# A change to a kernel

A Trainium2 kernel in raw Bass. Each change is traced through the code before it is run; then its result is given, and at the end why.

## The inputs

From the reference program:

~~~python
D_MODEL = 1024
BATCH = 1
SEQ = 256
DEPTH = 2
GRID_W = 64
CTX_LEN = 256
N_MIXERS = 3
D_FF = 4 * D_MODEL
DEEPNORM_ALPHA = (2 * DEPTH) ** 0.25
DEEPNORM_BETA = (8 * DEPTH) ** -0.25
LN_EPS = 1e-5
RMS_EPS = 1e-6
GLA_HEADS = 4
GLA_DK = D_MODEL // 2
GLA_DV = D_MODEL
GLA_HK = GLA_DK // GLA_HEADS
GLA_HV = GLA_DV // GLA_HEADS
GLA_RANK = 16
GLA_GATE_NORM = 16.0
GLA_CHUNK = 64
GLA_IN = 2 * GLA_DK + 2 * GLA_DV + 2 * GLA_RANK
SSD_DI = 2 * D_MODEL
SSD_HEADDIM = 64
SSD_HEADS = SSD_DI // SSD_HEADDIM
SSD_GROUPS = 8
SSD_REP = SSD_HEADS // SSD_GROUPS
SSD_STATE = 128
SSD_CONV = 5
SSD_CHUNK = 64
SSD_GN = SSD_GROUPS * SSD_STATE
SSD_CONV_DIM = SSD_DI + 2 * SSD_GN
SSD_IN = SSD_DI + SSD_CONV_DIM + 2 * SSD_HEADS
HY_ORDER = 2
HY_SHORT = 3
HY_EMB = 33
HY_FW = 64
HY_DECAY_TARGET = 1e-2
HY_FAST_DECAY = 0.3
HY_SLOW_DECAY = 1.5
HY_FILTER_GAIN = 0.05
HEAD_DIM = 64
ROPE_BASE = 10000.0
EPS = 1e-6
NEG_INF = -1e30
Q_BLOCK = 128
NA_HEADS = 8
NA_WIN_R = 8
NA_WIN_C = 16
def setup_inputs(seed=0):
    out = dict(first_inputs(seed))
    for name, value in second_inputs(seed + 1).items():
        if name != "x":
            out[name + "_2"] = value
    return out
def setup_inputs(seed=0):
    import zlib
    import numpy as np
    out = dict(_drawn_inputs(seed))
    spreads = {}
    factors = {'gla_b_a2': 5.122,
     'gla_norm': 8.0,
     'ssd_conv_b': 8.0,
     'ssd_d': 8.0,
     'ssd_norm': 8.0,
     'na_rpb_2': 8.0,
     'na_q_g_2': 8.0,
     'na_k_g_2': 8.0,
     'mla_cq_g_2': 8.0,
     'mla_ckv_g_2': 6.794,
     'mla_q_g_2': 8.0,
     'mla_k_g_2': 8.0,
     'diff_q_g_2': 8.0,
     'diff_k_g_2': 8.0,
     'diff_lk1_2': 5.045,
     'diff_lq2_2': 8.0,
     'diff_lk2_2': 3.063,
     'diff_subln_g_2': 3.768}
    for name, (base, spread) in spreads.items():
        noise = np.random.default_rng([zlib.crc32(name.encode()), seed]).standard_normal(out[name].shape)
        drawn = base * np.exp(spread * noise) if base else spread * noise
        out[name] = __import__('jax').numpy.asarray(drawn.astype(out[name].dtype))
    for name, factor in factors.items():
        out[name] = (out[name] * factor).astype(out[name].dtype)
    return out
~~~

## The kernel

This version passes the check below. Parts that the changes do not touch are left out, as marked.

~~~python
import math
from contextlib import ExitStack, contextmanager, nullcontext
import concourse.bass as bass
from concourse import mybir
from concourse.alu_op_type import AluOpType as ALU
F32 = mybir.dt.float32
F32R = mybir.dt.float32r
U8 = mybir.dt.uint8
ACT = mybir.ActivationFunctionType
AX_X = mybir.AxisListType.X
P = 128
D = 1024
KD = D // P
NCTX = 256
NLAT = 256
T = NCTX + NLAT
# ... lines 17 to 44 left out
FIRST = 3
# ... lines 46 to 58 left out
class Build:
# ... lines 60 to 75 left out
        self.phases = {}
# ... lines 77 to 81 left out
    def sem(self, name):
        name = SHARED.get(name, name)
        if name not in self.sems:
            self.sems[name] = self.ctx.enter_context(self.nc.semaphore(name))
            self.total[name] = self.base[name] = 0
        return self.sems[name]
    def tick(self, name, by=1):
        sem = self.sem(name)
        self.total[SHARED.get(name, name)] += by * self.times
        return sem
    def nth(self, name, n):
        self.sem(name)
        return self.base[SHARED.get(name, name)] + n
# ... lines 95 to 130 left out
        self.phases[phase] = (first, len(sources), t0, len(self.tiles) - t0)
# ... lines 132 to 137 left out
        self.phases[phase] = (len(self.slots), 0, g, 1)
# ... lines 139 to 163 left out
    def round_weights(self, act, upto):
        upto = min(upto, len(self.slots) - 1)
        for n in range(self.next_split["act"], upto + 1):
            if self.slots[n][3]:
                if self.round_nth[n] > RING:
                    name, count = self.split_release[self.round_nth[n] - 1 - RING]
                    act.wait_ge(self.sem(name), count)
                act.wait_ge(*self.weights_in(n))
                act.activation(self.part(self.whi_r, n), self.slot(n), ACT.Copy)\
                    .then_inc(self.tick("weights_rounded"), 1)
        self.next_split["act"] = max(self.next_split["act"], upto + 1)
# ... lines 175 to 184 left out
    def passes(self, n, cols, parts):
        hi, lo = self.part(self.whi_r, n), self.part(self.wlo_r, n)
        out = []
        for k in range(self.slots[n][1]):
            xh, xl = parts(k)
            out += [(hi[:, k, cols], xh), (hi[:, k, cols], xl), (lo[:, k, cols], xh)]
        return out
    def passes_by_token(self, n, parts):
        hi, lo = self.part(self.whi_r, n), self.part(self.wlo_r, n)
        out = []
        for k in range(self.slots[n][1]):
            xh, xl = parts(k)
            out += [(xh, hi[:, k, :]), (xl, hi[:, k, :]), (xh, lo[:, k, :])]
        return out
    def input(self, cols):
        return lambda k: (self.UH_r[:, k, cols[0]:cols[1]], self.UL_r[:, k, cols[0]:cols[1]])
    def evacuated(self, g):
        _, engine, nth = self.tiles[g]
# ... lines 203 to 220 left out
    def first_products(self, pe, n, g, cols, beside=None):
# ... lines 222 to 224 left out
        for k in range(KD):
# ... lines 226 to 228 left out
            for j, (a, e) in enumerate(cols):
                hi, lo = self.part(self.whi_r, n + j)[:, k, :], self.part(self.wlo_r, n + j)[:, k, :]
                xh, xl = self.input((a, e))(k)
                for i, (l, r) in enumerate(((hi, xh), (hi, xl), (lo, xh))):
# ... lines 233 to 236 left out
    def part_products(self, pe, n, g, cols, ks, start, stop):
        for k in ks:
            if not start:
                pe.wait_ge(self.sem("input_split"), self.nth("input_split", k + 1))
            for j in range(FIRST):
# ... lines 242 to 244 left out
                hi, lo = self.part(self.whi_r, n + j)[:, k, :], self.part(self.wlo_r, n + j)[:, k, :]
                xh, xl = self.input(cols)(k)
                for i, (l, r) in enumerate(((hi, xh), (hi, xl), (lo, xh))):
# ... lines 248 to 263 left out
    def first_products_by_token(self, pe, phase):
        s0, _, t0, _ = self.phases[phase]
        for s in range(VS):
            n = s0 + s
            hi, lo = self.part(self.whi_r, n), self.part(self.wlo_r, n)
            pe.wait_ge(*self.weights_split(n))
            for i in range(VK):
                k = s * VK + i
                pe.wait_ge(self.sem("input_split"), self.nth("input_split", k + 1))
                for j in range(TT):
                    xh, xl = self.tokens(k, j)
                    self.product(pe, t0 + j, lambda x: x, [(xh, hi[:, i, :]), (xl, hi[:, i, :]), (xh, lo[:, i, :])],
                                 first=k == 0, last=k == KD - 1, frees=i == VK - 1 and j == TT - 1)
    def tokens(self, k, j):
        return self.UH_r[:, k, j * P:(j + 1) * P], self.UL_r[:, k, j * P:(j + 1) * P]
    def sb(self, stack, name, shape, dt=F32):
        self.names[name] = self.names.get(name, -1) + 1
        if self.names[name]:
            name += f"_{self.names[name]}"
        return stack.enter_context(self.nc.sbuf_tensor(name, shape, dt))
def run_lengths(width, step):
    return [(a, min(a + step, width)) for a in range(0, width, step)]
def build(nc, d, out, dump=None, until=99):
    ctx = ExitStack()
    with ctx:
# ... lines 289 to 316 left out
        with ExitStack() as late:
            input_parts(b, late, False)
# ... lines 319 to 336 left out
def make_plan(b):
# ... lines 338 to 365 left out
    feature_major("gla_out", d["gla_w_out"][0], "dve", "dve")
# ... lines 367 to 423 left out
def ada_copy(b, act, phase, r, bank):
    g = b.phases[phase][2] + r
    before = ADA_ROUND[phase] + r
# ... lines 427 to 429 left out
    act.activation(b.ada_flat[:], b.psum[:, bank, :], ACT.Copy).then_inc(b.reads_out(g), 1)
# ... lines 431 to 458 left out
class VectorSums:
# ... lines 460 to 505 left out
    def copy_sums(self, act, g):
# ... lines 507 to 510 left out
        act.activation(b.ada_flat[:], b.psum[:, self.SUM, :], ACT.Copy).then_inc(b.tick("group_flat"), 1)
# ... lines 512 to 522 left out
    def copy_vector(self, act, g):
# ... lines 524 to 527 left out
        act.activation(b.ada_vec[:, 0:KD, :].rearrange("p (h t) v -> p h t v", h=2), self.turned(), ACT.Copy)\
            .then_inc(b.tick("group_copied"), 1)
    def finish(self, engine, g, copied):
# ... lines 531 to 540 left out
        at = where[1] + ((3 if blk else 6) * l + vec) * KD
        bias = b.cols[:, where[0], at:at + KD].rearrange("p (h t) -> p h t", h=2).unsqueeze(3).broadcast_to([P, 2, KD // 2, 2])
# ... lines 543 to 695 left out
def input_parts(b, st, raw=None):
    b.UH = b.sb(st, "input_hi", [P, KD, T])
    b.UL = b.sb(st, "input_lo", [P, KD, T])
    b.UH_r, b.UL_r = b.UH[:].bitcast(F32R), b.UL[:].bitcast(F32R)
    if raw is not False:
        b.raw = b.sb(st, "input_raw", [P, 2, T]) if raw is None else raw
# ... lines 702 to 713 left out
def round_input(b, act, k, seg):
    act.wait_ge(b.sem("modulated"), b.nth("modulated", k + 1))
    act.activation(b.UH_r[:, k, seg[0]:seg[1]], b.raw[:, k % 2, seg[0]:seg[1]], ACT.Copy)\
        .then_inc(b.tick("input_rounded"), 1)
def split_input(b, dve, k, seg):
    dve.wait_ge(b.sem("input_rounded"), b.nth("input_rounded", k + 1))
    dve.tensor_tensor(b.UL_r[:, k, seg[0]:seg[1]], b.raw[:, k % 2, seg[0]:seg[1]], b.UH[:, k, seg[0]:seg[1]],
# ... lines 721 to 737 left out
class LayerSums:
    SHIFT, SUM, SQUARES = 4, 5, 6
    RING = 4
    def __init__(self, b, st, l, gate, seg, g0, late, rate=None, sq=None, acc=None):
# ... lines 742 to 760 left out
    def tensor_last(self, pe):
# ... lines 762 to 772 left out
        add(self.SUM, self.tile(KD - 1), False).then_inc(b.tick("layer_summed"), 1)
        pe.wait_ge(b.sem("tile_squared"), b.nth("tile_squared", KD))
        add(self.SQUARES, self.sq[:, (KD - 1) % self.RING, :], False).then_inc(b.tick("layer_summed"), 1)
    def scalar(self, act, m):
        b = self.b
        if m == 0:
            act.wait_ge(b.sem("mean_spread"), b.nth("mean_spread", 1))
            act.activation(self.shift[:], b.psum[:, self.SHIFT, 0:self.n], ACT.Copy, scale=1.0 / P)\
# ... lines 781 to 823 left out
def layer_norm_stage(b, l, i, seg, dst, follow=None, room=None, bring=None):
# ... lines 825 to 829 left out
    w0 = (2 * l + i) * KD
    st = ExitStack()
    with st:
# ... lines 833 to 838 left out
        def wide(c):
            return b.cols[:, c[0], c[1] + w0:c[1] + w0 + KD].unsqueeze(2).broadcast_to([P, KD, 2])
        def tile(k):
            return b.H1[:, k, a:e]
        with b.stage() as block:
            @block.sync
            def _(sp):
# ... lines 846 to 849 left out
                else:
                    b.load(sp, q0 + FIRST - 1 + RAW)
# ... lines 852 to 875 left out
            def _(act):
# ... lines 877 to 884 left out
                for k in range(KD):
                    act.wait_ge(b.sem("scaled"), b.nth("scaled", k + 1))
# ... lines 887 to 893 left out
                    else:
                        act.activation(dst[:, k, a:e], tile(k), ACT.Identity, bias=column(b, C_LNB, w0 + k),
                                       scale=column(b, C_LNG, w0 + k)).then_inc(b.tick("layer_normed"), 1)
                        if k >= 2:
                            act.wait_ge(b.sem("square_added"), b.nth("square_added", k - 1))
                        act.activation(sq[:, k % 2, :], tile(k), ACT.Square, bias=column(b, C_LNB, w0 + k),
                                       scale=column(b, C_LNG, w0 + k)).then_inc(b.tick("norm_squared"), 1)
            @block.vector
            def _(dve):
                def centre(k):
                    dve.tensor_tensor(tile(k), tile(k), b.psum[:, MEAN, 0:n], ALU.subtract).then_inc(b.tick("centred"), 1)
                def scale(k):
                    dve.wait_ge(b.sem("centred"), b.nth("centred", k + 1))
                    dve.tensor_tensor(tile(k), tile(k), b.psum[:, RATE, 0:n], ALU.mult).then_inc(b.tick("scaled"), 1)
                mu, mm, var = (stat[:, j, 0:nt] for j in range(3))
                dve.wait_ge(b.sem("layer_summed"), b.nth("layer_summed", -1))
# ... lines 910 to 913 left out
                dve.wait_ge(b.sem("layer_summed"), b.nth("layer_summed", 0))
# ... lines 915 to 932 left out
                if follow:
                    split_input(b, dve, KD - 1, seg)
            @block.gpsimd
            def _(pool):
                if follow:
                    sh, sc = (0, KD) if follow[1] == 0 else (3 * KD, 4 * KD)
                    pool.wait_ge(b.sem("vectors_shifted"), b.all("vectors_shifted"))
                    pool.tensor_tensor(gains[:, 0], b.mod1[:, follow[0], sc:sc + KD, :], wide(C_LNG), ALU.mult)
                    pool.tensor_tensor(gains[:, 1], b.mod1[:, follow[0], sc:sc + KD, :], wide(C_LNB), ALU.mult)\
                        .then_inc(b.tick("gains_ready"), 1)
                    pool.wait_ge(b.sem("gains_ready"), b.nth("gains_ready", 1))
                    pool.tensor_tensor(gains[:, 1], gains[:, 1], b.mod1[:, follow[0], sh:sh + KD, :], ALU.add)\
                        .then_inc(b.tick("gains_ready"), 1)
                    b.split_weights(pool, "pool", follow[2] + RING - 1)
def finish_layer(b, l, seg, dst):
# ... lines 948 to 950 left out
    st = ExitStack()
    with st:
        second = l == 0
        if second:
            input_parts(b, st)
# ... lines 956 to 976 left out
        layer_norm_stage(b, l, 0, seg, b.H1, (l, 1, u0, t0, [seg] * FIRST), None, None if second else bring_tokens)
        with b.stage() as block:
# ... lines 979 to 1005 left out
            def _(pe):
# ... lines 1007 to 1014 left out
                for i in range(2):
                    for j in range(0 if i else FIRST, HT):
# ... lines 1017 to 1022 left out
                        if not second and i == 0 and FIRST <= j < FIRST + KD // 2:
                            turn_tokens(2 * (j - FIRST))
                            turn_tokens(2 * (j - FIRST) + 1)
# ... lines 1026 to 1046 left out
            def _(act):
                def round_hidden(i, j):
                    act.wait_ge(b.sem("squared"), b.nth("squared", i * HT + j + 1))
                    act.activation(hid_hi_r[:, j, :], hid[:, j % NH, :], ACT.Copy).then_inc(b.tick("hidden_rounded"), 1)
                def context(i, j):
                    if i == 0 and FIRST < j <= FIRST + KD // 2:
                        for k in range(2 * (j - FIRST - 1), 2 * (j - FIRST)):
                            act.wait_ge(b.sem("tile_turned"), b.nth("tile_turned", k + 1))
                            act.activation(b.H2[:, k, 0:NCTX], b.psum[:, 4 + k % 4, 0:NCTX], ACT.Copy)\
                                .then_inc(b.tick("tile_copied"), 1)
                    if i == 0 and FIRST < j <= FIRST + KD:
                        k = j - FIRST - 1
# ... lines 1059 to 1067 left out
                    if i and 1 <= j <= KD:
                        k = j - 1
                        act.wait_ge(b.sem("scaled"), b.nth("scaled", k + 1))
                        act.activation(b.UH_r[:, k, 0:NCTX], context_raw[:, k % 2, :], ACT.Identity, bias=b.mod2[:, 0, k, 1:2])\
                            .then_inc(b.tick("input_rounded"), 1)
# ... lines 1073 to 1104 left out
            def _(pool):
# ... lines 1106 to 1108 left out
                else:
                    b.split_weights(pool, "pool", n0 + FIRST - 1)
            @block.vector
            def _(dve):
# ... lines 1113 to 1116 left out
                def context(i, j):
                    if i == 0 and FIRST < j <= FIRST + KD:
                        k = j - FIRST - 1
# ... lines 1120 to 1130 left out
                    if i and 2 <= j <= KD + 1:
                        k = j - 2
                        dve.wait_ge(b.sem("input_rounded"), b.nth("input_rounded", k + 1))
                        dve.scalar_tensor_tensor(b.UL_r[:, k, 0:NCTX], context_raw[:, k % 2, :], b.mod2[:, 0, k, 1:2],
                                                 b.UH[:, k, 0:NCTX], ALU.add, ALU.subtract).then_inc(b.tick("input_split"), 1)
                    if i and j < KD:
                        if j >= 2:
                            dve.wait_ge(b.sem("input_split"), b.nth("input_split", j - 1))
                        dve.scalar_tensor_tensor(context_raw[:, j % 2, :], b.H2[:, j, 0:NCTX], b.mod2[:, 0, KD + j, 1:2],
                                                 context_rate[:], ALU.mult, ALU.mult).then_inc(b.tick("scaled"), 1)
# ... lines 1141 to 1159 left out
                            if second:
                                vectors.add(dve, HT + 2 * m)
                                vectors.add(dve, HT + 2 * m + 1)
                sums.vector(dve, (lambda m: m < 5 and [vectors.add(dve, 6 * KD + n) for n in range(2 * m - 2, 2 * m) if n >= 0])
                            if second else None)
    if dst is not None:
        layer_norm_stage(b, l, 1, seg, dst)
def gla_layer(b):
    st = ExitStack()
    with st:
        qk = b.sb(st, "gla_qk", [P, GH, 2, T])
        v = b.sb(st, "gla_v", [P, TT, D])
        gate = b.sb(st, "gla_gate", [P, KD, T])
        cum = b.sb(st, "gla_cum", [P, 2, GH, T])
        qT, kT = qk[:, :, 0, :], qk[:, :, 1, :]
        stat = b.sb(st, "gla_stat", [P, GH, TT])
        oT = qk[:].rearrange("p h a t -> p (h a) t")
        room = [x[:].rearrange(s) for x, s in ((qk, "p h a t -> p (h a t)"), (v, "p t n -> p (t n)"),
                                               (gate, "p k t -> p (k t)"), (cum, "p z h t -> p (z h t)"))]
        gla_project(b, qT, kT, v, gate, cum, room)
        gla_core(b, qk, v, cum, oT, stat)
        gla_out(b, oT, gate, stat)
def add_squares(b, pe, bank, sq):
    for vt in range(2):
        for t in range(TT):
            ins = pe.matmul(b.psum[:, bank, t:t + 1], sq[:, vt, t * P:(t + 1) * P], b.ones[:, 0:1],
                            start=vt == 0 and t == 0, stop=vt == 1 and t == TT - 1, skip_group_check=True)
    ins.then_inc(b.tick("square_added"), 1)
def gla_project(b, qT, kT, v, gate, cum, room):
    d = b.dram
    st = ExitStack()
    with st:
        input_parts(b, st)
# ... lines 1193 to 1202 left out
        with b.stage() as block:
            a0, _, at, _ = b.phases["gla_a"]
# ... lines 1205 to 1229 left out
            def _(pe):
                front.tensor(pe)
                b.first_products_by_token(pe, "gla_v0")
                def logits(n):
                    z, h = n // GH, n % GH
                    if n == 0:
                        pe.wait_ge(*b.evacuated(at))
# ... lines 1237 to 1266 left out
            def _(act):
# ... lines 1268 to 1288 left out
                for j in range(TT):
                    b.round_weights(act, b.last_slot(vt + j) + AHEAD)
                    act.wait_ge(b.sem("product_done"), vt + j + 1)
                    act.activation(v[:, j, 0:512], b.bank(vt + j), ACT.Copy).then_inc(b.reads_out(vt + j), 1)
                b.round_weights(act, a0 + AHEAD)
                act.wait_ge(b.sem("product_done"), at + 1)
                act.activation(aT[:], b.bank(at)[P - 2 * GRANK:P, :], ACT.Copy).then_inc(b.reads_out(at), 1)
                for s in range(2):
                    for j in range(4):
# ... lines 1298 to 1301 left out
                        act.activation(dst, b.bank(g), ACT.Copy, scale=GDK ** -0.5 if s == 0 else 1.0)\
# ... lines 1303 to 1320 left out
            def _(dve):
# ... lines 1322 to 1343 left out
                for n in range(RING - 1, end):
                    gated = n - 3 * RING
                    if 0 <= gated < 2 * GH:
                        sum_gates(gated)
                    b.split_weights(dve, "dve", n)
                    for m in range(ADDED[n - 1], ADDED[n]):
                        vectors.add(dve, m)
# ... lines 1351 to 1356 stand in the diff
                        start=t == 0, stop=t == TT - 1, skip_group_check=True)
    ins.then_inc(b.tick("rate_spread"), 1)
def gla_core(b, qk, v, cum, oT, stat):
    d = b.dram
# ... lines 1361 to 1369 left out
    st = ExitStack()
    with st:
# ... lines 1372 to 1395 left out
        def crossed(x, start, step, s, stride=None):
            return bass.AP(x.tensor, x.offset + start, [x.ap[0], [step, 2], [2 * s, T // (2 * s)], [stride, s]])
# ... lines 1398 to 1404 left out
        def subtract_next(dve, o, h):
            o, x, y = o, cum[:, 0, h, :], cum[:, 1, h, :]
            step = y.offset - x.offset
            dve.tensor_tensor(bass.AP(o.tensor, o.offset + 1, [o.ap[0], [-1, 2], [2, T // 2]]),
                              bass.AP(x.tensor, x.offset + 1, [x.ap[0], [step - 1, 2], [2, T // 2]]),
                              bass.AP(x.tensor, x.offset, [x.ap[0], [step + 1, 2], [2, T // 2]]),
# ... lines 1411 to 1421 left out
        with b.stage() as block:
# ... lines 1423 to 1529 left out
            def _(act):
# ... lines 1531 to 1535 left out
                def half_edges():
                    for z in range(2):
                        middle = cum[:, z, :, :].rearrange("p h (c r) -> p h c r", r=P)[:, :, :, P // 2 - 1 + z]
                        for i in range(2):
                            ins = act.activation(middles[:, i, z], middle, ACT.Copy, scale=(2 * i - 1) * INV)
                    ins.then_inc(b.tick("hat_edges"), 1)
                def half_factors(h, i):
# ... lines 1543 to 1546 left out
                    for z in range(2):
                        for c in range(CH):
                            at = c * P + (1 - z if i == 0 else z) * P // 2
                            cols = slice(at, at + P // 2)
# ... lines 1551 to 1560 left out
                def hats(h):
                    for z in range(2):
                        edge = cum[:, z, h, :].rearrange("p (c r) -> p c r", r=P)[:, :, (P - 1) * (1 - z)]
                        ins = act.activation(edges[:, z, :], edge, ACT.Copy, scale=INV)
# ... lines 1565 to 1577 left out
                def copy_keys(h, z):
# ... lines 1579 to 1581 left out
                    act.activation(kh[:, z, :, :].rearrange("p t k -> p (t k)"), b.psum[:, TURNED, :], ACT.Copy)\
                        .then_inc(b.tick("key_hat_copied"), 1)
                def copy_output(h):
                    for vt in range(2):
                        act.wait_ge(b.sem("output_made"), b.nth("output_made", 2 * h + vt + 1))
                        act.activation(oT[:, 2 * h + vt, :], b.psum[:, OUT[vt], :], ACT.Copy)\
                            .then_inc(b.tick("output_copied"), 1)
                def square_output(h):
# ... lines 1590 to 1592 left out
                    for vt in range(2):
                        act.activation(sq[:, vt, :], oT[:, 2 * h + vt, :], ACT.Square).then_inc(b.tick("tile_squared"), 1)
                def copy_sums(h):
                    act.wait_ge(b.sem("square_added"), b.nth("square_added", h + 1))
                    act.activation(stat[:, h, :], b.psum[:, OUT[0], 0:TT], ACT.Copy).then_inc(b.tick("sums_copied"), 1)
                def copy_vectors(r):
# ... lines 1599 to 1601 left out
                    act.activation(vec, ada_turned(b, TURNED), ACT.Copy).then_inc(b.tick("vectors_copied"), 1)
# ... lines 1603 to 1607 left out
                for j in range(TT):
                    act.wait_ge(b.sem("product_done"), vt + j + 1)
                    act.activation(v[:, j, 512:D], b.bank(vt + j), ACT.Copy).then_inc(b.reads_out(vt + j), 1)
# ... lines 1611 to 1629 left out
                            copy_keys(h, n - 4)
                        if (h, n) in SUMS_OUT:
                            ada_copy(b, act, "ada_core", SUMS_OUT[h, n], ADA)
                act.wait_ge(b.sem("sums_copied"), b.nth("sums_copied", GH - 1))
# ... lines 1634 to 1640 stand in the diff
                def finish_vectors(r):
                    pool.wait_ge(b.sem("vectors_copied"), b.nth("vectors_copied", r + 1))
                    ada_finish(b, pool, 1 + r, vec)
                for r in range(2):
# ... lines 1645 to 1727 left out
                states(GH - 1, 1)
                states(GH - 1, 2)
                dve.wait_ge(b.sem("deviation_ready"), b.nth("deviation_ready", 1))
                dve.reciprocal(stat[:, 0:GH - 1, :], stat[:, 0:GH - 1, :]).then_inc(b.tick("rates_ready"), 1)
def gla_out(b, oT, gate, stat):
    st = ExitStack()
    with st:
        input_parts(b, st, False)
        squares = b.sb(st, "gla_squares", [P, 4, T])
        sums = LayerSums(b, st, 0, 2, ALL, b.phases["gla_out"][2], FIRST, sq=squares)
        with b.stage() as block:
            w0, _, wt, _ = b.phases["gla_out"]
            LAST = GH - 1
            RATE = (4, 5, 6, 7)
            SUM = b.banks[wt + FIRST][0]
            @block.sync
            def _(sp):
                b.stream(sp, "gla_out")
            @block.tensor
            def _(pe):
                def last_head(k):
                    if k == 1:
                        pe.wait_ge(b.sem("squared"), b.nth("squared", 2))
                        add_squares(b, pe, SUM, squares)
# ... lines 1752 to 1755 left out
                b.first_products(pe, w0, wt, [ALL] * FIRST, last_head)
                pe.wait_ge(*b.weights_split(w0 + FIRST))
                pairs = b.passes(w0 + FIRST, slice(0, P), b.input(ALL))
                b.product(pe, wt + FIRST, lambda x: x, pairs[0:3 * KD // 2], last=False, frees=False)
                sums.tensor_shift(pe)
                b.product(pe, wt + FIRST, lambda x: x, pairs[3 * KD // 2:], first=False)
                for j in range(FIRST + 1, KD):
                    b.products(pe, "gla_out", j, ALL, b.input(ALL))
                sums.tensor_last(pe)
# ... lines 1765 to 1780 stand in the diff
                        for j in range(FIRST):
                            sums.scalar(act, j)
                    elif m > FIRST:
                        sums.scalar(act, m - 1)
                sums.scalar(act, KD - 1)
            @block.vector
            def _(dve):
                def gated(m):
# ... lines 1789 to 1791 left out
                        dve.wait_ge(b.sem("tile_squared"), b.nth("tile_squared", 0))
                    dve.tensor_tensor(oT[:, m, :], oT[:, m, :], gate[:, m, :], ALU.mult).then_inc(b.tick("gated"), 1)
                def scaled(m):
                    dve.wait_ge(b.sem("gated"), b.nth("gated", m + 1))
                    dve.wait_ge(b.sem("rate_spread"), b.nth("rate_spread", m // 2 + 1 - LAST))
# ... lines 1797 to 1813 stand in the diff
                        dve.reciprocal(stat[:, LAST, :], stat[:, LAST, :]).then_inc(b.tick("rates_ready"), 1)
                    if m + 2 < KD:
# ... lines 1816 to 1822 stand in the diff
    st = ExitStack()
    with st:
        xs = b.sb(st, "ssd_x", [P, TT, SDI])
        bt = b.sb(st, "ssd_b", [P, NCTX // P, SG * SN])
# ... lines 1827 to 1840 left out
def ssd_project(b, xs, bt, bT, cT, z, s, tok, dskip, rows, pick, unit, hide):
# ... lines 1842 to 1849 left out
    st = ExitStack()
    with st:
        conv = b.sb(st, "ssd_conv", [P, NC, T])
        input_parts(b, st, conv[:, 0:2, :])
# ... lines 1854 to 1857 left out
        layer_norm_stage(b, 0, 1, ALL, b.H1, (1, 0, d0, dtile, [ALL] + [LAT] * (FIRST - 1)), tri[:, 0])
        with b.stage() as block:
# ... lines 1860 to 1867 left out
            def _(pe):
                for m in range(FIRST - 1, zn):
# ... lines 1870 to 1892 left out
            def _(act):
# ... lines 1894 to 1898 left out
                act.activation(dx[:], b.bank(dtile)[P - R:P, :], ACT.Copy).then_inc(b.reads_out(dtile), 1)
# ... lines 1900 to 1918 left out
                act.activation(pick_r[0:R, :], b.ident[0:R, 0:R], ACT.Copy)
                act.activation(pick_r[R:P, :], b.ident[R:P, R:P], ACT.Copy)
                act.activation(unit_r, b.ident[:], ACT.Copy).then_inc(b.tick("picks_ready"), 1)
# ... lines 1922 to 1924 left out
                act.activation(rows_r[0:R, :], raw[:, 0:3 * P], ACT.Copy)
                act.activation(wt[:, 0:NCTX], wt[:, 0:NCTX], ACT.Exp, scale=-1.0).then_inc(b.tick("decay_factors"), 1)
                def copy(m):
# ... lines 1928 to 1930 left out
                    act.activation(dst, b.psum[:, 4 + m % 4, 0:n * P].rearrange("p (t f) -> p t f", t=n), ACT.Copy)\
# ... lines 1932 to 2007 left out
def ssd_core(b, xs, bt, bT, cT, y, gates, s, tok, dskip, rows, pick, unit, hide, power):
# ... lines 2009 to 2019 left out
    st = ExitStack()
    with st:
# ... lines 2022 to 2035 left out
        with b.stage() as block:
# ... lines 2037 to 2150 left out
            def _(act):
                act.wait_ge(b.sem("cum_ready"), b.nth("cum_ready", 0))
                for h in range(SH // 2):
                    ins = act.activation(work[:, 3, h * SHD:(h + 1) * SHD], xs[:, 1, h * SHD:(h + 1) * SHD], ACT.Copy,
                                         scale=tok[:, 5, SH + h:SH + h + 1])
                ins.then_inc(b.tick("weighted_act"), 1)
                def copy_state(i):
                    act.wait_ge(b.sem("state_made"), b.nth("state_made", i + 1))
                    z, a = i // 2, i % 2 * SDI // 2
                    act.activation(s[:, z, a:a + SDI // 2], psum[:, z * SDI + a:z * SDI + a + SDI // 2], ACT.Copy)\
                        .then_inc(b.tick("state_copied"), 1)
                def squares(g):
# ... lines 2163 to 2169 left out
                for g in range(SG):
                    if g >= NE:
                        act.wait_ge(b.sem("mixed"), b.nth("mixed", g - NE + 1))
                    if g > NE:
                        squares(g - NE - 1)
# ... lines 2175 to 2184 left out
                    if g == SG - 1:
                        ada_copy(b, act, "ada_scan", 0, ADA)
                        act.wait_ge(b.sem("vectors_turned"), b.nth("vectors_turned", 1))
                        act.activation(vec, ada_turned(b, ADA), ACT.Copy).then_inc(b.tick("vectors_copied"), 1)
                for g in range(SG - NE - 1, SG):
                    squares(g)
# ... lines 2191 to 2259 left out
def ssd_out(b, y, s, power):
    NF = SDI // P
    st = ExitStack()
    with st:
# ... lines 2264 to 2271 left out
        with b.stage() as block:
            w0, _, wt, wn = b.phases["ssd_out"]
# ... lines 2274 to 2278 left out
            def _(pe):
                def passes(s):
                    k0 = s % 2 * KD
                    return b.passes(w0 + s, slice(0, P), lambda k: (yh_r[:, k0 + k, :], yl_r[:, k0 + k, :]))
                def first_product(f):
                    s, k = f // KD, f % KD
                    pe.wait_ge(b.sem("output_split"), b.nth("output_split", f + 1))
                    if k == 0:
                        pe.wait_ge(*b.weights_split(w0 + s))
# ... lines 2288 to 2296 left out
                for s in range(2, 2 * wn):
                    pe.wait_ge(*b.weights_split(w0 + s))
# ... lines 2299 to 2303 left out
            def _(act):
                b.round_weights(act, w0 + 1)
                act.wait_ge(b.sem("mixed"), b.nth("mixed", 0))
                for f in range(NF):
                    act.wait_ge(b.sem("mixed_gated"), b.nth("mixed_gated", f // 2 + 1 - SG))
                    act.activation(yh_r[:, f, :], feature(f), ACT.Copy, scale=column(b, C_SSDN, f))\
                        .then_inc(b.tick("output_rounded"), 1)
                b.round_weights(act, w0 + 2)
# ... lines 2312 to 2321 left out
            def _(dve):
# ... lines 2323 to 2326 left out
                b.split_weights(dve, "dve", w0 + 1)
                for f in range(NF):
                    split_output(f)
                b.split_weights(dve, "dve", w0 + 2)
# ... lines 2331 to 2335 left out
def attention_layer(b, l, out):
    last = l == DEPTH - 1
    seg = LAT if last else ALL
    st = ExitStack()
    with st:
        o = b.sb(st, "att_o", [P, 3, BW // P, T])
        with ExitStack() as heads:
# ... lines 2343 to 2346 left out
            with ExitStack() as latent:
                at = b.nc.sbuf_base
                n = {"q": qk, "k": b.sb(latent, "mla_k", [P, MLH, T]), "v": m["v"], "z": o[:, 1], "spare": o[:, 2, 0:2]}
                with ExitStack() as ranks:
                    size = QL // P * T
                    c = {"cq": [b.nc.alloc_sbuf_tensor_at(f"mla_cq_{x}_{l}", [P, QL // P, T], F32, offset=at + 4 * size * i)
                                for i, x in enumerate(("hi", "lo"))],
                         "ckv": [b.sb(ranks, f"mla_ckv_{x}", [P, KVL // P, T]) for x in ("hi", "lo")],
# ... lines 2355 to 2365 left out
def input_norm(b, l):
# ... lines 2367 to 2372 left out
    st = ExitStack()
    with st:
# ... lines 2375 to 2377 left out
        with b.stage() as block:
# ... lines 2379 to 2382 left out
            def _(pe):
# ... lines 2384 to 2394 left out
                else:
                    spread()
                    b.first_products(pe, n0, g0, [LAT] * FIRST)
            @block.scalar
            def _(act):
# ... lines 2400 to 2404 left out
                for u, ((c, d), v, k) in enumerate(units):
                    act.wait_ge(b.sem("scaled"), b.nth("scaled", u + 1))
                    act.activation(b.UH_r[:, k, c:d], raw[:, u % 2, :], ACT.Identity, bias=b.mod2[:, l, k, v:v + 1])\
                        .then_inc(b.tick("input_rounded"), 1)
            @block.vector
            def _(dve):
                def split(u):
                    (c, d), v, k = units[u]
                    dve.wait_ge(b.sem("input_rounded"), b.nth("input_rounded", u + 1))
                    dve.scalar_tensor_tensor(b.UL_r[:, k, c:d], raw[:, u % 2, :], b.mod2[:, l, k, v:v + 1], b.UH[:, k, c:d],
                                             ALU.add, ALU.subtract).then_inc(b.tick("input_split"), 1)
# ... lines 2416 to 2418 left out
                for u, ((c, d), v, k) in enumerate(units):
                    if u >= 2:
                        dve.wait_ge(b.sem("input_split"), b.nth("input_split", u - 1))
                    dve.scalar_tensor_tensor(raw[:, u % 2, :], b.H2[:, k, c:d], b.mod2[:, l, KD + k, v:v + 1],
                                             b.psum[:, RATE, c:d], ALU.mult, ALU.mult).then_inc(b.tick("scaled"), 1)
                    if u:
                        split(u - 1)
                split(len(units) - 1)
# ... lines 2427 to 2443 left out
def deviation_for_norm(b, act, n, rstd, rows, cols, width):
    act.wait_ge(b.sem("square_added"), b.nth("square_added", n + 1))
    if n >= 2:
        act.wait_ge(b.sem("normed"), b.nth("normed", n - 1))
# ... lines 2448 to 2450 left out
def scale_for_norm(b, dve, n, x, rstd, rows, cols, gain):
# ... lines 2452 to 2456 left out
    dve.scalar_tensor_tensor(x, x, gain, r, ALU.mult, ALU.mult).then_inc(b.tick("normed"), 1)
def turn_for_rope(b, pe, n, turn, x):
    rows = turn.shape[0]
    pe.wait_ge(b.sem("normed"), b.nth("normed", n + 1))
# ... lines 2461 to 2472 left out
def project_heads(b, l, kind, seg, m):
# ... lines 2474 to 2476 left out
    st = ExitStack()
    with st:
# ... lines 2479 to 2490 left out
        with b.stage() as block:
# ... lines 2492 to 2509 left out
            def _(pe):
                for n in range(8):
# ... lines 2512 to 2515 left out
                    if rope or n >= FIRST:
# ... lines 2517 to 2535 left out
            def _(act):
                b.round_weights(act, q0 + 1)
                for n in range(8):
                    b.round_weights(act, b.last_slot(qt + n) + AHEAD)
                    act.wait_ge(b.sem("product_done"), qt + n + 1)
                    act.activation(tile(n), b.bank(qt + n)[:, cols[n][0]:cols[n][1]], ACT.Copy)\
# ... lines 2542 to 2548 left out
                for j in range(TT):
                    act.wait_ge(b.sem("product_done"), vt + j + 1)
                    act.activation(m["v"][:, j, :], b.bank(vt + j), ACT.Copy).then_inc(b.reads_out(vt + j), 1)
# ... lines 2552 to 2584 left out
def project_latent(b, l, seg, m, c):
# ... lines 2586 to 2598 left out
    st = ExitStack()
    with st:
# ... lines 2601 to 2625 left out
        with b.stage() as block:
# ... lines 2627 to 2637 left out
            def _(pe):
# ... lines 2639 to 2698 left out
                def turn_unit(u):
# ... lines 2700 to 2703 left out
                    elif j in latent:
                        pe.wait_ge(b.sem("normed"), b.nth("normed", u + 1))
# ... lines 2706 to 2724 left out
            def _(act):
                def square(u):
# ... lines 2727 to 2734 left out
                    else:
# ... lines 2736 to 2738 left out
                        act.activation(m["v"][:, j, :].rearrange("p (b h c) -> p b h c", b=2, c=MNOPE),
                                       made(u)[:, :, :, MNOPE:P], ACT.Copy, scale=rate[:, 1, j:j + 1])\
# ... lines 2741 to 2750 left out
                def copy(u):
# ... lines 2752 to 2754 left out
                    for i in range(2):
                        act.wait_ge(b.sem("tile_turned"), b.nth("tile_turned", 2 * u + i + 1))
                        act.activation(m[kind][0:MQK, GH2 * i:GH2 * (i + 1), tokens(j)],
                                       b.psum[0:MQK, TURNED + i, :].rearrange("p (h t) -> p h t", h=GH2), ACT.Copy,
# ... lines 2759 to 2774 left out
            def _(dve):
# ... lines 2776 to 2822 left out
                def scale(u):
# ... lines 2824 to 2830 left out
                    if kind == "q":
                        dve.tensor_tensor(halves(y), made(u), halves(r.unsqueeze(2)).broadcast_to([P, 2, GH2, MQK]), ALU.mult)\
                            .then_inc(b.tick("unit_scaled"), 1)
                        if j in latent:
                            dve.wait_ge(b.sem("unit_scaled"), b.nth("unit_scaled", u + 1))
                            rope(y[:, :, TAIL], j - 2, 0)
                            dve.tensor_tensor(y[:, :, TAIL], tmp[:, 0], tmp[:, 1], ALU.add).then_inc(b.tick("normed"), 1)
# ... lines 2838 to 2862 left out
def attend_pairs(b, l, r, m, last, fill):
# ... lines 2864 to 2876 left out
    st = ExitStack()
    with st:
# ... lines 2879 to 2894 left out
        with b.stage() as block:
# ... lines 2896 to 2935 left out
            def _(pe):
# ... lines 2937 to 2970 left out
                if near:
                    pe.wait_ge(b.sem("normed"), b.nth("normed", 0))
# ... lines 2973 to 2994 left out
            def _(act):
# ... lines 2996 to 3004 left out
                def copy(n):
                    for a in range(2):
# ... lines 3007 to 3009 left out
                        act.activation(probT[:, a, 0:keys(n)], b.psum[:, TURNED[a], 0:keys(n)], ACT.Copy)\
                            .then_inc(b.tick("turned_copied"), 1)
                if near:
                    act.wait_ge(b.sem("normed"), b.nth("normed", 0))
# ... lines 3014 to 3072 left out
class LatentFill:
# ... lines 3074 to 3083 left out
    def lead(self, at):
        return self.s0 + min(at // KD, self.count - 1) + AHEAD
# ... lines 3086 to 3116 left out
    def scalar(self, act, a, e):
        b = self.b
        for j in self.finished(a, e):
# ... lines 3120 to 3122 left out
            if j < 5:
                (hi, _), i, _ = self.rank[j]
# ... lines 3125 to 3127 left out
                act.activation(hi[:].bitcast(F32R)[:, i, c0:c1], src[:, c0:c1], ACT.Copy, scale=self.gain(j))\
                    .then_inc(b.tick("rank_rounded"), 1)
            elif j == 5:
                ins = act.activation(self.kr[MNOPE:MQK, :], src[P - MROPE:P, :], ACT.Copy)
# ... lines 3132 to 3144 left out
    def vector(self, dve, a, e):
        b = self.b
        for j in self.finished(a, e):
            if j < 5:
                g, (c0, c1) = self.t0 + j, self.cols[j]
                (hi, lo), i, _ = self.rank[j]
                dve.wait_ge(b.sem("rank_rounded"), b.nth("rank_rounded", j + 1))
                dve.scalar_tensor_tensor(lo[:].bitcast(F32R)[:, i, c0:c1], b.bank(g)[:, c0:c1], self.gain(j), hi[:, i, c0:c1],
# ... lines 3153 to 3160 left out
    def pool_lead(self, pool, at):
        self.b.split_weights(pool, "pool", self.lead(at))
# ... lines 3163 to 3166 left out
class MixFill:
# ... lines 3168 to 3179 left out
    def lead(self, at):
        t = next((t for t, x in enumerate(self.ends) if x > at), self.count - 1)
# ... lines 3182 to 3201 left out
    def pool_lead(self, pool, at):
# ... lines 3203 to 3211 left out
def mix_tensor(b, pe, l, r, seg, oh_r, ol_r, nth, tiles=range(2 * KD)):
# ... lines 3213 to 3263 left out
def round_branch(b, act, o, oh_r, r, seg):
    act.activation(oh_r[:, :, seg[0]:seg[1]], o[:, r, :, seg[0]:seg[1]], ACT.Copy).then_inc(b.tick("branch_rounded"), 1)
# ... lines 3266 to 3269 left out
def attend_maps(b, l, m, last, fill):
# ... lines 3271 to 3289 left out
    st = ExitStack()
    with st:
# ... lines 3292 to 3298 left out
        with b.stage() as block:
# ... lines 3300 to 3366 left out
            def _(act):
# ... lines 3368 to 3375 left out
                def copy(n):
# ... lines 3377 to 3379 left out
                    act.activation(probT[:, 0:keys(n)], b.psum[:, TURNED, 0:keys(n)], ACT.Copy)\
# ... lines 3381 to 3462 left out
def merge(b, l, seg, o, out):
    a, e = seg
    y = b.H1
    st = ExitStack()
    with st:
# ... lines 3468 to 3482 left out
        with b.stage() as block:
            first = b.phases[f"mix{l}_2"][0]
            w0, _, wt, _ = b.phases[f"merge{l}"]
# ... lines 3486 to 3497 left out
            def _(pe):
                for _ in mix_tensor(b, pe, l, 2, seg, oh_r, ol_r, 1, range(1, 2 * KD)):
                    pass
                b.first_products(pe, w0, wt, [seg] * FIRST)
# ... lines 3502 to 3508 left out
                for j in range(FIRST, KD):
                    b.products(pe, f"merge{l}", j, seg, b.input(seg))
                    if not norm:
                        for i in range(FIRST) if j == FIRST else (j - 1,):
# ... lines 3513 to 3526 left out
            def _(act):
# ... lines 3528 to 3532 left out
                for j in range(KD):
# ... lines 3534 to 3537 left out
                    act.activation(b.UH_r[:, j, a:e], y[:, j, a:e], ACT.Copy).then_inc(b.tick("input_rounded"), 1)
                def copy(j):
                    act.wait_ge(b.sem("tile_turned"), b.nth("tile_turned", j + 1))
                    act.activation(tok[:, :, j * P:(j + 1) * P], b.psum[:, 4 + j % 4, 0:NLAT].rearrange("p (t f) -> p t f", t=2),
                                   ACT.Copy).then_inc(b.tick("tile_copied"), 1)
                for j in range(KD):
                    b.round_weights(act, w0 + j + AHEAD)
                    if not norm:
                        for i in range(FIRST) if j == FIRST + 1 else (j - 2,) if j > FIRST + 1 else ():
# ... lines 3547 to 3562 left out
            def _(dve):
                b.split_weights(dve, "dve", first + 1)
                split_branch(b, dve, o, oh, ol_r, 2, seg, 1)
                def split_sum(j):
                    dve.wait_ge(b.sem("input_rounded"), b.nth("input_rounded", j + 1))
# ... lines 3568 to 3605 left out
    st = ExitStack()
# ... lines 3607 to 3668 left out
    for name, rot, at, width in (("mla", MROPE, MNOPE, MQK), ("diff", 64, 0, P)):
# ... lines 3670 to 3709 left out
~~~

## The check

Each version is built for the chip and then run in the instruction-level simulator with its race detector on. The run must end, and the outputs must be finite and agree with the reference within bounds. A version can fail by a data race, a semaphore race, a deadlock, NaN or inf, wrong values, a read of memory that it has not written, or a refusal by the build. The simulator fills memory that was never written with NaN and refuses most reads of bytes that still belong to an earlier tile.

## Change 1, to the kernel above

~~~diff
--- before.py
+++ after.py
@@ -1351,6 +1351,9 @@
                     if n in (3 * RING + 3, 5 * RING):
                         vectors.finish(dve, {15: 0, 20: 1}[n], False)
                 vectors.finish(dve, 2, False)
+def round_output(b, act, oT, m):
+    act.wait_ge(b.sem("normed"), b.nth("normed", m + 1))
+    act.activation(b.UH_r[:, m, :], oT[:, m, :], ACT.Copy).then_inc(b.tick("input_rounded"), 1)
 def spread_rate(b, pe, stat, h):
     for t in range(TT):
         ins = pe.matmul(b.psum[:, 4 + h, t * P:(t + 1) * P], stat[:, h, t:t + 1].broadcast_to([P, P]), b.ident[:],
@@ -1634,7 +1637,8 @@
                 act.activation(stat[:, 0:GH - 1, :], stat[:, 0:GH - 1, :], ACT.Sqrt, bias=b.eps[:, 1:2], scale=1.0 / GDV)\
                     .then_inc(b.tick("deviation_ready"), 1)
                 copy_vectors(1)
-                b.round_weights(act, b.phases["gla_out"][0])
+                b.round_weights(act, b.phases["gla_out"][0] + FIRST - 1)
+                round_output(b, act, oT, 0)
                 copy_output(GH - 1)
             @block.gpsimd
             def _(pool):
@@ -1765,16 +1769,15 @@
             @block.scalar
             def _(act):
                 act.wait_ge(b.sem("output_copied"), b.nth("output_copied", 0))
+                round_output(b, act, oT, 1)
                 for vt in range(2):
                     act.activation(squares[:, vt, :], oT[:, 2 * LAST + vt, :], ACT.Square).then_inc(b.tick("squared"), 1)
-                b.round_weights(act, w0 + FIRST - 1)
-                for m in range(KD):
+                for m in range(2, KD):
                     if m == 3:
                         act.wait_ge(b.sem("square_added"), b.nth("square_added", 1))
                         act.activation(stat[:, LAST, :], b.psum[:, SUM, 0:TT], ACT.Sqrt, bias=b.eps[:, 1:2], scale=1.0 / GDV)\
                             .then_inc(b.tick("deviation_ready"), 1)
-                    act.wait_ge(b.sem("normed"), b.nth("normed", m + 1))
-                    act.activation(b.UH_r[:, m, :], oT[:, m, :], ACT.Copy).then_inc(b.tick("input_rounded"), 1)
+                    round_output(b, act, oT, m)
                 for m in range(KD):
                     b.round_weights(act, w0 + m + AHEAD)
                     if m == FIRST:
@@ -1797,17 +1800,18 @@
                     dve.scalar_tensor_tensor(oT[:, m, :], oT[:, m, :], column(b, C_GLAN, m % 2), b.psum[:, RATE[m // 2], :],
                                              ALU.mult, ALU.mult).then_inc(b.tick("normed"), 1)
                 def split(m):
-                    dve.wait_ge(b.sem("input_rounded"), b.nth("input_rounded", m + 1))
+                    dve.wait_ge(b.sem("input_rounded"), b.nth("input_rounded", m))
                     dve.tensor_tensor(b.UL_r[:, m, :], oT[:, m, :], b.UH[:, m, :], ALU.subtract).then_inc(b.tick("input_split"), 1)
                 gated(0)
                 gated(1)
                 gated(2)
                 b.split_weights(dve, "dve", w0)
                 scaled(0)
+                scaled(1)
                 b.split_weights(dve, "dve", w0 + 1)
-                scaled(1)
                 split(0)
                 b.split_weights(dve, "dve", w0 + FIRST - 1)
+                split(1)
                 for m in range(1, KD):
                     if m == 4:
                         dve.wait_ge(b.sem("deviation_ready"), b.nth("deviation_ready", 1))
@@ -1816,7 +1820,8 @@
                         gated(m + 2)
                     if m + 1 < KD:
                         scaled(m + 1)
-                    split(m)
+                    if m > 1:
+                        split(m)
                 dve.wait_ge(b.sem("vectors_shifted"), b.nth("vectors_shifted", 0))
                 sums.vector(dve)
 def ssd_layer(b):
~~~

### Trace

1. Hunks in order.
- Hunk 1 adds `round_output(b, act, oT, m)`: it waits `normed` at `nth(m + 1)`, copies `oT[:, m, :]` into `b.UH_r[:, m, :]`, and ticks `input_rounded`.
- Hunk 2, `gla_core` ScalarE: `round_weights` now goes up to slot `w0 + 2` instead of `w0`; `round_output(b, act, oT, 0)` is added before `copy_output(GH - 1)`.
- Hunk 3, `gla_out` ScalarE: `round_output(.., 1)` moves ahead of the two Squares; `round_weights(w0 + FIRST - 1)` is removed; the loop runs m = 2..7.
- Hunk 4, `gla_out` VectorE: `split(m)` waits `input_rounded` at `nth(m)` instead of `nth(m + 1)`; `scaled(1)` moves ahead of `split_weights(w0 + 1)`; `split(1)` is added before the loop.
- Hunk 5: the loop calls `split(m)` only for m > 1.

2. What does `b.UH_r` name inside `gla_core`? `input_parts` assigns `b.UH = b.sb(st, "input_hi", [P, KD, T])` and `b.UH_r`. `gla_project` calls `input_parts(b, st)` inside its own `with st:`, and that stack closes on return. `gla_out` calls `input_parts(b, st, False)` only when it is entered, after `gla_core(b, qk, v, cum, oT, stat)` in `gla_layer`. The diff does not move that call. The printed lines of `gla_core` hold no `input_parts` call; lines 1361 to 1395, its allocations, are left out. By the printed lines, `round_output(.., 0)` writes 2 KiB per partition (T = 512 fp32) through the released `input_hi` of `gla_project`. `gla_out`'s `split(0)` and the TensorE products read the new tensor, which `sb` names `input_hi_1`. Under that name nothing writes k = 0 any more: the loop starts at 2, and the early call covers only m = 1. Both tensors are the first allocation after `gla_layer`'s own, so their addresses may coincide, and `gla_core`'s buffers may overlap them too. Whether the builder accepts an access pattern of a released tensor is not given by any printed line, and the Trainium skill does not say. The finding is a misplaced write, and it matters only if the instruction issues.

3. Does it issue? Its wait is `act.wait_ge(b.sem("normed"), b.nth("normed", m + 1))` with m = 0. `nth` returns `self.base[...] + n`. The printed uses show that the base is the count at entry to the stage. `gla_out` opens with `nth("output_copied", 0)`, meaning everything `gla_core` ticked, and `ssd_out` uses `nth("mixed", 0)` the same way. In `gla_core` the wait therefore asks for one `normed` increment beyond the count at that stage's entry.

4. Who ticks `normed` inside `gla_core`? For `oT`, the producer is `scaled(m)` in `gla_out`: `dve.scalar_tensor_tensor(oT[:, m, :], ...).then_inc(b.tick("normed"), 1)`. The other printed ticks are `scale_for_norm` and `scale(u)` in `project_latent`, both in the attention layers, later. The printed VectorE tail of `gla_core` is `states(GH - 1, 1)`, `states(GH - 1, 2)` and the reciprocal ticking `rates_ready`; no `normed`. The diff does not move `gated(0)` or `scaled(0)` into `gla_core`: hunk 4 still shows `gated(0)` and `scaled(0)` as context in `gla_out`. `sem` maps names through `SHARED`, whose table is left out; no printed line gives `normed` a partner ticked in this stage. The first increment the wait can meet is `scaled(0)` of the next stage.

5. Can `scaled(0)` run while ScalarE stands at that wait? The Trainium skill, "PSUM — Partial Sum Buffer", states that the ScalarE and VectorE queues are strict FIFO. So `copy_output(3)`, which follows the new call, does not start, and `output_copied` stays 2 short (vt = 0, 1). ScalarE's `gla_out` code is not reached either. The body of `b.stage()` is left out. If a stage ends with all engines meeting, VectorE never enters `gla_out` and the hang is immediate. The next step takes the case without such a meeting.

6. Without a barrier, VectorE order is `gated(0)`, `gated(1)`, `gated(2)`, `split_weights(w0)`, `scaled(0)`. The waits of `gated` at lines 1789 to 1791 are left out. `split_weights(w0)` follows the rounding of slot `w0`, which ScalarE issues before its new wait, so that is met. `scaled(0)` waits `gated` at `nth(1)` and `rate_spread` at `nth(0 // 2 + 1 - 3) = nth(-2)`, the first of three spreads ticked in the earlier stage, behind `rates_ready`. That chain starts from the Sqrt, which precedes the new wait. In this case `scaled(0)` could release ScalarE, provided the base of `normed` is equal in both stages, and the fault of step 2 would then surface. Which case holds? The passing code reallocates SBUF between stages: `gla_out` takes `input_hi`, `input_lo` and `gla_squares` over space that `gla_core` just released. Its ScalarE opens with a wait at `nth("output_copied", 0)` on its own earlier writes, and VectorE waits `nth("tile_squared", 0)` and `nth("rate_spread", -2)` on work of the earlier stage. Those backward waits suggest that a stage end is not a full completion barrier. The reuse of released space still needs the new stage's writes ordered after the old stage's readers. The printed lines leave this open.

7. The counts in hunks 3 to 5, taking the m = 0 tick as part of `gla_out`'s base. ScalarE ticks `input_rounded` for m = 1..7, giving base + 1 .. base + 7. `split(0)` waits base + 0, `split(1)` base + 1, `split(4)` base + 4, `split(7)` base + 7. Each matches its producer. `input_split` is still ticked 8 times in order 0..7, which `first_products` counts.

8. New cycle inside `gla_out`? ScalarE waits `normed` base + 2 first. VectorE reaches `scaled(1)` after `scaled(0)`, needing `gated` base + 2 and `rate_spread` `nth(-2)`, both earlier. The Squares then follow, and TensorE's `last_head(1)` waits `squared` base + 2, which those Squares give. At m = 3 ScalarE waits `square_added`; TensorE needs `input_split` for k = 0, and `split(0)` waits only base + 0. At m = 4 VectorE waits `deviation_ready`, given at ScalarE's m = 3. The loop's m = 1 trip runs `gated(3)`, `scaled(2)` and no split. This part closes.

9. The longer `round_weights` in `gla_core` rounds slots `w0 + 1` and `w0 + 2`, waiting on `weights_in(n)` and `split_release`. `b.stream(sp, "gla_out")` belongs to the next stage; which slots `gla_core` preloads is left out. If only `w0` is loaded there, this wait blocks as well, ahead of step 3's. It can only add to the hang. `next_split["act"]` advances, so no slot is rounded twice.

10. Weighing. The first altered instruction with a fault is the `normed` wait in `gla_core`, whose only printed producer lies in the following stage. At any joining of engines between the stages it cannot be met on any schedule, and `copy_output(3)` stays behind it. The stale `b.UH_r` write and the unwritten `input_hi_1[:, 0, :]` come after that wait and appear only if it is released across stages; they would show as a race or a read of another tile's bytes, unless the build rejects the released tensor first. Either way a pass is unlikely. The forecast is a deadlock with ScalarE standing at `normed` in `gla_core`.

Verdict before the run: it deadlocks (chance of passing: 3 in 100).

### Result

The version read memory that it had not written, or went out of bounds.

~~~text
RuntimeError: Attempt to read data for sbuf tensor input_hi_1 (id: 50) accessed memory that's potentially conflicting with
  - input_hi (line 283, 
~~~

## Trying a fix

Step 2 found it: the message's `input_hi_1` (id 50) is the tensor of `gla_out`, and `input_hi` the released one that `gla_core` writes for k = 0. The read is likely `split(0)`, whose count `nth(0)` demands no write. The message is cut after "line 283".

~~~diff
--- before.py
+++ after.py
@@ -1639,5 +1639,4 @@
                 copy_vectors(1)
                 b.round_weights(act, b.phases["gla_out"][0] + FIRST - 1)
-                round_output(b, act, oT, 0)
                 copy_output(GH - 1)
             @block.gpsimd
@@ -1770,4 +1769,5 @@
             def _(act):
                 act.wait_ge(b.sem("output_copied"), b.nth("output_copied", 0))
+                round_output(b, act, oT, 0)
                 round_output(b, act, oT, 1)
                 for vt in range(2):
@@ -1801,5 +1801,5 @@
                                              ALU.mult, ALU.mult).then_inc(b.tick("normed"), 1)
                 def split(m):
-                    dve.wait_ge(b.sem("input_rounded"), b.nth("input_rounded", m))
+                    dve.wait_ge(b.sem("input_rounded"), b.nth("input_rounded", m + 1))
                     dve.tensor_tensor(b.UL_r[:, m, :], oT[:, m, :], b.UH[:, m, :], ALU.subtract).then_inc(b.tick("input_split"), 1)
                 gated(0)
~~~

Tile 0 is now rounded into `input_hi_1` inside `gla_out`, still ahead of the Squares, and `split(m)` again waits for its own increment, 1 to 8. `scaled(0)` and `scaled(1)` precede `split(0)` and need no rounding, so no cycle forms. The early rounding of slots up to `w0 + 2` stays. The remaining risk is ordering against readers of reused space, or weight loads in left-out lines. A pass is likely. Chance of passing: 85 in 100.

The patched version passed the check.

The run confirms the repair in the simulator; the patched version was not run on a chip. It cures the fault and gives up only the rounding of tile 0 in `gla_core`, ahead of `copy_output(GH - 1)`. "demands no write" is false: by step 7's base, `nth(0)` demands the `gla_core` increment, but its write goes to the released tensor. That `split(0)` made the read stays likely.

## Why change 1 failed

The simulator, by its stated rule, refuses most reads of bytes that still belong to an earlier tile, and a count on `input_rounded` does not show which tensor was written. Before the change, `gla_out` wrote all `KD` tiles after its own `input_parts(b, st, False)`, and `split(m)` waited for `nth(m + 1)`, so write and read used one tensor. Whether a chip is harmed is not settled: both tensors likely share an address, but `gla_core`'s allocations over those bytes are left out (not run).

The trace in hindsight. Step 2 found the cause exactly: "Under that name nothing writes k = 0 any more". Step 10 then ranked it below a deadlock that it forecast: "At any joining of engines between the stages it cannot be met on any schedule". That rested on a stage barrier of which step 6 itself said "The printed lines leave this open". The failing run fits step 6's case without a meeting, in which `scaled(0)` of the next stage releases ScalarE. By step 7's base, `split(0)` waits for the increment that follows that wait, so if `split(0)` made the refused read, the `normed` wait had been met. The patched version takes the call out of `gla_core` and so does not test that wait. The missing write followed from the printed lines, unless left-out lines of `gla_core` rebound `b.UH`, while the hang needed an unprinted barrier, so the missing write should have ranked first. Step 9's possible block in `round_weights` is no hang: the patched version keeps that call and passes.

To carry over. When a write moves into an earlier stage, check which tensor a rebound name such as `b.UH_r` holds at that point and whether the later reader's tensor still gets every tile written. Rank such a fault, which follows from the printed lines, above a deadlock that needs an unprinted stage barrier.
